# A change to a kernel

A Trainium2 kernel in Tile. Each change is traced through the code before it is run; then its result is given, and at the end why.

## The inputs

From the reference program:

~~~python
D_MODEL = 1024
BATCH = 1
SEQ = 512
DEPTH = 1
CHUNK = 64
Q_BLOCK = 128
POOL_WIDTH = D_MODEL // 2
POOL_WINDOWS = (2, 4, 8, 16)
N_POOL_GROUPS = len(POOL_WINDOWS)
POOL_GROUP = POOL_WIDTH // N_POOL_GROUPS
SB_HEAD_DIM = 64
SB_HEADS = (D_MODEL // 2) // SB_HEAD_DIM
SB_WIDTH = SB_HEADS * SB_HEAD_DIM
IN_WIDTH = POOL_WIDTH + 3 * SB_WIDTH
N_BRANCHES = 2
D_FF = 4 * D_MODEL
RMS_EPS = 1e-6
DEPTH_2 = 2
MIX_WIDTH = D_MODEL
MLA_HEADS = 8
MLA_NOPE_DIM = 64
MLA_ROPE_DIM = 32
MLA_V_DIM = 64
MLA_Q_LORA = 384
MLA_KV_LORA = 256
MLA_WIDTH = MLA_HEADS * MLA_V_DIM
ROPE_THETA = 10000.0
CONV_CH = MIX_WIDTH - MLA_WIDTH
CONV_GROUPS = 8
CONV_K = 31
IN_COLS = MLA_Q_LORA + MLA_KV_LORA + MLA_ROPE_DIM + 2 * CONV_CH
D_FF_2 = 2816
FFN_CONV_K = 3
EPS = 1e-6
_drawn_inputs = setup_inputs
def setup_inputs(seed=0):
    out = dict(first_inputs(seed))
    for name, value in second_inputs(seed + 1).items():
        if name != "x":
            out[name + "_2"] = value
    return out
def setup_inputs(seed=0):
    import zlib
    import numpy as np
    out = dict(_drawn_inputs(seed))
    spreads = {}
    factors = {'g_pre_mix': 2.958,
     'pool_scale': 4.649,
     'b_gate': 8.0,
     'g_post_mix': 3.762,
     'g_pre_mlp': 4.089,
     'g_post_mlp': 4.772,
     'g_mix_2': 8.0,
     'g_q_2': 8.0,
     'g_kv_2': 8.0,
     'b_dw_conv_2': 7.993,
     'g_conv_ln_2': 32.679,
     'b_conv_ln_2': 29.356,
     'g_ffn_2': 7.875,
     'b_dw_ffn_2': 8.0,
     'g_final_2': 7.784}
    for name, (base, spread) in spreads.items():
        noise = np.random.default_rng([zlib.crc32(name.encode()), seed]).standard_normal(out[name].shape)
        drawn = base * np.exp(spread * noise) if base else spread * noise
        out[name] = __import__('jax').numpy.asarray(drawn.astype(out[name].dtype))
    for name, factor in factors.items():
        out[name] = (out[name] * factor).astype(out[name].dtype)
    return out
~~~

## The kernel

This version passes the check below. Parts that the changes do not touch are left out, as marked.

~~~python
import math
from collections import deque
from itertools import zip_longest
import numpy as np
import concourse.bass as bass
import concourse.bacc as bacc
import concourse.tile as tile
from concourse import mybir
from concourse.bass_utils import run_bass_kernel_spmd
from concourse.masks import make_identity
F32 = mybir.dt.float32
FR = mybir.dt.float32r
# ... lines 13 to 16 left out
PSUM = bass.MemoryType.PSUM
P = 128
S = 512
D = 1024
KT = D // P
# ... lines 22 to 24 left out
SBH, SBD = 8, 64
# ... lines 26 to 29 left out
FIRST1 = 4
EARLY = ((0,), (1,), (2,), (3, 4))
HELD = (5,)
GATE_ORDER = (5, 0, 1, 2, 3, 4, 6, 7)
NL = 2
H2 = 8
QL, KVL, ROPE = 384, 256, 32
CONV_K = 31
# ... lines 38 to 44 stand in the diff
BANKS = (("av", 1), ("t", 2), ("mm", 1), ("mm", 1), ("s", 1), ("s", 1))
POOL_BLOCKS = 1
POOL_TAPS = 1
PACE_GLU, PACE_ROPE, PACE_RANK, PACE_HEAD = 4, 1, 2, 2
OUT_TILES = 2
OUT_POOL = (2, 5)
LAG = 5
OUTER_LAG = 1
FILL_FIRST = 8
FILL = (6, 4, 4, 5)
WHOLE = (slice(0, S),)
HALVES = (slice(0, S // 2), slice(S // 2, S))
SCALE2 = 1.0 / math.sqrt(96.0)
UNIT = 8
# ... lines 59 to 64 stand in the diff
        for i in range(0, len(blocks), UNIT):
            units.append(blocks[i : i + UNIT])
    def tiles(name, l, kts, cols):
        return [(name, l, P * k, cols) for k in kts]
    def outer(name, l, nk, colsets):
        return [(name, l, P * k, c) for k in range(nk) for c in colsets]
    k8 = range(KT)
    add(outer("w_in", None, KT, [_span(1536 + P * c) for c in range(4)]))
    for p in range(5):
        if p < 4:
            add(tiles("w_in", None, k8, _span(512 + P * p)))
            add(tiles("w_in", None, k8, _span(1024 + P * p)))
        if p > 0:
            for i in EARLY[p - 1]:
                for half in range(2):
                    add(tiles("w_gate", None, k8, _span(half * D + P * i)))
            add(tiles("w_in", None, k8, _span(P * (p - 1))))
    for i in HELD:
        for half in range(2):
            add(tiles("w_gate", None, k8, _span(half * D + P * i)))
    add([("w_pool_mix", g, 0, _span(0)) for g in range(4)])
    for i in GATE_ORDER:
        late = i not in HELD and not any(i in e for e in EARLY)
        if late:
            add(tiles("w_gate", None, k8, _span(P * i)))
        add(tiles("w_br_pool", None, range(4), _span(P * i)) + tiles("w_br_sb", None, range(4), _span(P * i)))
        if late:
            add(tiles("w_gate", None, k8, _span(D + P * i)))
    for i in range(KT):
        add(tiles("w_out", None, k8, _span(P * i)))
    for c in range(NF1 // CHUNK1):
        fs = list(range(c * CHUNK1, (c + 1) * CHUNK1))
        if c == 0:
            add(outer("w_up", None, KT, [_span(P * f) for f in fs[:FIRST1]]))
            fs = fs[FIRST1:]
        for f in fs:
            add(tiles("w_up", None, k8, _span(P * f)))
        for m in range(KT):
            add(tiles("w_down", None, range(c * CHUNK1, (c + 1) * CHUNK1), _span(P * m)))
    perm = np.concatenate([np.arange(16, 32), np.arange(16)])
    for l in range(NL):
        cr = QL + KVL
        ca, cg = cr + ROPE, cr + ROPE + 512
        add(outer("w_in_2", l, KT, [_span(ca), _span(cg), _span(ca + P), _span(cg + P)]))
        for i in range(2, GLU_EARLY):
            add(tiles("w_in_2", l, k8, _span(ca + P * i)))
            add(tiles("w_in_2", l, k8, _span(cg + P * i)))
        add(tiles("w_in_2", l, k8, np.concatenate([cr + np.arange(32)] * 2 + [cr + perm] * 2)))
        for j in range(2):
            add(tiles("w_in_2", l, k8, _span(QL + P * j)))
        for j in range(3):
            add(tiles("w_in_2", l, k8, _span(P * j)))
        for i in range(GLU_EARLY, 4):
            add(tiles("w_in_2", l, k8, _span(ca + P * i)))
            add(tiles("w_in_2", l, k8, _span(cg + P * i)))
        vcols = np.concatenate([h * P + 64 + np.arange(64) for h in range(H2)])
        add(outer("w_ukv_2", l, 2, [vcols[_span(P * c)] for c in range(4)]))
        for p in range(4):
            kc = np.concatenate([(2 * p + e) * P + np.arange(64) for e in range(2)])
            qe, qo = 2 * p * 96, (2 * p + 1) * 96
            even = np.concatenate([qe + np.arange(64), qe + 64 + np.arange(32), qe + 64 + perm])
            odd = np.concatenate([qo + 64 + np.arange(32), qo + 64 + perm, qo + np.arange(64)])
            add(
                tiles("w_ukv_2", l, range(2), kc)
                + tiles("w_uq_2", l, range(3), even)
                + tiles("w_uq_2", l, range(3), odd)
            )
        for half in range(2):
            for cols in (range(2), range(2, 4), range(4, NYB)) if half == 0 else (range(NYB),):
# ... lines 134 to 159 stand in the diff
        ("pool_scale", None, 512),
        ("b_gate", None, 2 * D),
        ("g_post_mix", None, D),
        ("g_pre_mlp", None, D),
        ("g_post_mlp", None, D),
        ("g_final_2", None, D),
    ]
    for l in range(NL):
        items += [
            ("g_mix_2", l, D),
# ... lines 170 to 175 left out
            ("g_ffn_2", l, D),
            ("w_dw_ffn_2", l, 3 * 2 * FF2),
            ("b_dw_ffn_2", l, 2 * FF2),
# ... lines 179 to 184 left out
def shape_constants():
    inv_freq = (np.float32(1.0) / (np.float32(10000.0) ** (np.arange(0, 32, 2, dtype=np.float32) / np.float32(32)))).astype(np.float32)
    freq = np.zeros(P, np.float32)
    phase = np.full(P, math.pi / 2)
    freq[64:] = np.tile(inv_freq, 4)
    phase[96:112] = math.pi
    phase[112:] = 0.0
    ph_h = np.floor(phase * 1024) / 1024
    cols = [freq, ph_h, phase - ph_h]
    for w in WINDOWS:
        for t in range(16):
            cols.append(np.full(P, w / min(t + 1, w)))
    return np.stack(cols, axis=1).astype(np.float32)
NCONST = 3 + 16 * len(WINDOWS)
def pack_vectors(inputs):
    items, _, n = vector_plan()
    cols = []
    for name, l, size in items:
        v = inputs[name] if l is None else inputs[name][l]
        if v.ndim == 2:
            k, c = v.shape
            cols.append(v.T.reshape(c // P, P, k).transpose(1, 0, 2).reshape(P, -1))
        else:
            cols.append(v.reshape(-1, P).T)
    return np.ascontiguousarray(np.concatenate(cols, axis=1))
def cody(x, bits):
# ... lines 211 to 220 stand in the diff
        self.table, self.table_users = None, []
    def setup(self, ctx):
        tc, nc = self.tc, self.nc
        self.ctx = ctx
        pool = lambda name, bufs=1, **k: ctx.enter_context(tc.tile_pool(name=name, bufs=bufs, **k))
        self.const = pool("const")
        self.wp = pool("wp", 4, reuse_waits="tile")
        self.xp = pool("xp", KT, reuse_waits="tile")
        self.rp = pool("rp", 2, reuse_waits="tile")
        c = self.const
        items, self.off, nv = vector_plan()
        self.vec = c.tile([P, nv], F32, name="vec")
        self.cst = c.tile([P, NCONST], F32, name="cst")
        self.first_gain = c.tile([P, KT], F32, name="g0")
        self.first_loads()
        self.ident = c.tile([P, P], F32, name="ident")
        make_identity(nc, self.ident)
        self.ones = c.tile([P, P], F32, name="ones")
        nc.gpsimd.memset(self.ones, 1.0)
        self.e0 = c.tile([P, 1], F32, name="e0")
        nc.gpsimd.memset(self.e0, 0.0)
        nc.gpsimd.memset(self.e0[0:1, :], 1.0)
        self.te = c.tile([P, S], F32, name="te")
# ... lines 244 to 249 stand in the diff
            nc.gpsimd.memset(t, -math.log(2.0 * n) / 3.0)
            self.lna[n] = t
    def first_loads(self):
        dma = self.nc.sync.dma_start
        dma(out=self.first_gain, in_=self.vec_d[:, 0:KT])
        self.x = []
        for i in range(KT):
            t = self.xp.tile([P, S], F32, name="x")
            dma(out=t, in_=self.xT[i * P : (i + 1) * P, :])
            self.x.append(t)
# ... lines 260 to 262 left out
        dma(out=self.vec, in_=self.vec_d)
        dma(out=self.cst, in_=self.cst_d)
    def load_x(self, eng):
        self.x = []
        for i in range(KT):
            t = self.xp.tile([P, S], F32, name="x")
            eng.dma_start(out=t, in_=self.xT[i * P : (i + 1) * P, :])
            self.x.append(t)
    def v(self, name, l, i, n=1):
        o = self.off[name, l]
        if o == 0:
            return self.first_gain[:, i : i + n]
        return self.vec[:, o + i : o + i + n]
    TABLES = {
# ... lines 277 to 279 left out
        AF.Silu: "silu_and_others",
# ... lines 281 to 285 left out
    def act(self, func, **kw):
        name = self.TABLES[func]
        if name != self.table:
            load = self.nc.scalar.preload_act_table_set(name)
            for ins in self.table_users:
                self.issue_behind(load, ins)
            self.table, self.table_users, self.table_load = name, [], load
        ins = self.nc.scalar.activation(func=func, **kw)
        self.issue_behind(ins, self.table_load)
        self.table_users.append(ins)
        return ins
    def prep(self, u, eng=None):
        nc = self.nc
        n = len(self.plan[u]) * P
# ... lines 300 to 311 stand in the diff
            self.cur += 1
            self.blk = 0
        while self.prepped < min(self.cur + 1 + ahead, len(self.plan)):
            self.prep(self.prepped)
            self.prepped += 1
        hi, lo = self.units[self.cur]
        b = self.blk
        self.blk += n
        assert self.blk <= len(self.plan[self.cur])
        return hi[:, b * P : (b + n) * P], lo[:, b * P : (b + n) * P]
    def mm3(self, ps, wb, xb, start, stop, **kw):
        mm = self.nc.tensor.matmul
        mm(ps, lhsT=wb[0], rhs=xb[0], start=start, stop=False, **kw)
        mm(ps, lhsT=wb[0], rhs=xb[1], start=False, stop=False, **kw)
        mm(ps, lhsT=wb[1], rhs=xb[0], start=False, stop=stop, **kw)
    def proj(self, pool, tag, acts, between=None, ps=None):
        if ps is None:
            ps = pool.tile([P, S], F32, name=tag)
        for k, a in enumerate(acts):
            self.mm3(ps, self.take(), a, k == 0, k == len(acts) - 1)
            if k == LAG and between is not None:
                between()
        return ps
    def proj_steps(self, pool, tag, acts, done):
        ps = pool.tile([P, S], F32, name=tag)
        for k, a in enumerate(acts):
            self.mm3(ps, self.take(), a, k == 0, k == len(acts) - 1)
            if k == len(acts) - 1:
                done(ps)
            yield
    def proj_outer(self, pool, tag, acts, n, parts=WHOLE, between=None):
# ... lines 343 to 348 stand in the diff
        assert n * len(acts) == 4 * UNIT
        w = [self.take(ahead=AHEAD if j < UNIT else 0) for j in range(n * len(acts))]
        for i, cs in enumerate(parts):
            for k, a in enumerate(acts):
                if i == 0 and k == OUTER_LAG and between is not None:
                    between()
                for j, ps in enumerate(pss):
                    self.mm3(ps[:, cs], w[k * n + j], [t[:, cs] for t in a], k == 0 and i == 0, k == len(acts) - 1, skip_group_check=True)
        return pss
    def proj_halves(self, pool, tag, acts, n, done, finish):
        w = [[self.take(ahead=AHEAD if j == 0 and k < UNIT else 2) for k in range(len(acts))] for j in range(n)]
        ready = None
        for cs in HALVES:
            for j in range(n):
                ps = pool.tile([P, S // 2], F32, name=tag)
                for k, a in enumerate(acts):
                    self.mm3(ps, w[j][k], [t[:, cs] for t in a], k == 0, k == len(acts) - 1)
                    if k == LAG and ready is not None:
                        finish(ready)
# ... lines 368 to 370 left out
    def split(self, pool, src, tags, scale=None, lo_eng=None):
        hi, lo = (pool.tile([P, S], FR, name=t) for t in tags)
        self.split_into(hi, lo, src, scale, lo_eng)
        return hi, lo
    def split_into(self, hi, lo, src, scale=None, lo_eng=None):
        nc = self.nc
        if scale is None:
            nc.scalar.copy(out=hi, in_=src)
            self.last_lo = (lo_eng or nc.vector).tensor_tensor(out=lo, in0=src, in1=hi.bitcast(F32), op=ALU.subtract)
# ... lines 380 to 382 left out
    def sq_add(self, acc, src, first, eng=None):
# ... lines 384 to 386 left out
        else:
            sq = self.rp.tile([P, S], F32, name="sq")[:, : src.shape[1]]
            nc.scalar.activation(out=sq, in_=src, func=AF.Square)
            (eng or nc.vector).tensor_tensor(out=acc, in0=acc, in1=sq, op=ALU.add)
    def square(self, src):
        sq = self.rp.tile([P, S], F32, name="sq")[:, : src.shape[1]]
        self.nc.scalar.activation(out=sq, in_=src, func=AF.Square)
        return sq
    def new_acc(self):
        return self.rp.tile([P, S], F32, name="acc", bufs=2)
    def total(self, pp, tag, acc, *more):
        full = pp.tile([P, S], F32, name=tag)
        n = acc.shape[1]
        parts = (acc,) + more
        for i, a in enumerate(parts):
            self.nc.tensor.matmul(full[:, :n], lhsT=self.ones, rhs=a, start=i == 0, stop=i == len(parts) - 1)
        return full[:, :n], full[:, n:]
    def rsqrt(self, out, src, n, dst=None):
        nc = self.nc
        a = (2.0 * n) ** (-1.0 / 3.0)
        self.act(AF.Ln, out=out, in_=src, scale=1.0 / n, bias=self.epst)
        self.act(AF.Exp, out=out, in_=out, scale=-0.5, bias=self.lna[n])
        nc.vector.scalar_tensor_tensor(out=src, in0=src, scalar=n * EPS, in1=out, op0=ALU.add, op1=ALU.mult)
        nc.vector.scalar_tensor_tensor(out=src, in0=src, scalar=-1.0, in1=out, op0=ALU.mult, op1=ALU.mult)
        nc.vector.scalar_tensor_tensor(out=out if dst is None else dst, in0=src, scalar=3.0 * n * a * a, in1=out, op0=ALU.add, op1=ALU.mult)
    def norm_in(self, pool, gname, l, on_pool=KT - 2):
        nc = self.nc
        acc = self.new_acc()
        acts = [tuple(pool.tile([P, S], FR, name=t) for t in ("xh", "xl")) for _ in range(KT)]
        def split(cs=WHOLE[0], produce=None):
            for i in range(KT):
                if produce is not None:
                    produce(i, cs)
# ... lines 420 to 429 stand in the diff
        at = {}
        def norm(pp, tag, cs, *sqs):
            tot, spare = self.total(pp, tag, acc[:, cs], *sqs)
            if scale is not None:
                V.tensor_tensor(out=tot, in0=tot, in1=scale[1][:, cs], op=ALU.mult)
            self.rsqrt(f[:, cs], tot, D, tot)
            if scale is not None:
                V.tensor_tensor(out=tot, in0=tot, in1=scale[0][:, cs], op=ALU.mult)
            at[cs.start] = tot, spare
        def residual(part):
            def add(i, cs):
                fac, spare = at[cs.start]
                V.tensor_tensor(out=spare, in0=part[i][:, cs], in1=fac, op=ALU.mult)
                V.tensor_tensor(out=self.x[i][:, cs], in0=self.x[i][:, cs], in1=spare, op=ALU.add)
            return add
        return norm, residual
    def column(self, pool, pp, tag, row):
        ps = pp.tile([P, S], F32, name=tag)
        for t in range(4):
            self.nc.tensor.matmul(ps[:, t : t + 1], lhsT=row[:, t * P : (t + 1) * P], rhs=self.e0, start=t == 0, stop=t == 3)
# ... lines 450 to 452 left out
    def block1(self):
        tc, nc = self.tc, self.nc
        mm = nc.tensor.matmul
        V, A, G = nc.vector, nc.scalar, nc.gpsimd
        cb1 = tc.tile_pool(name="cb1", bufs=1, reuse_waits="tile")
        c = cb1.__enter__()
        xg = tc.tile_pool(name="xg", bufs=KT, side="right", reuse_waits="tile")
        xgp = xg.__enter__()
        br = tc.tile_pool(name="br", bufs=4, reuse_waits="tile")
        brp = br.__enter__()
        zg_ = tc.tile_pool(name="zg", bufs=2 * sum(map(len, EARLY)) + 4, reuse_waits="tile")
        zgp = zg_.__enter__()
        at = tc.tile_pool(name="at", bufs=1, reuse_waits="tile")
        atp = at.__enter__()
        pt_ = tc.tile_pool(name="pt", bufs=3, reuse_waits="tile")
        pt = pt_.__enter__()
        pp_ = tc.tile_pool(name="pp1", bufs=1, space=PSUM, reuse_waits="tile")
        pp = pp_.__enter__()
# ... lines 471 to 473 left out
            def tile(self, shape, dt, name):
                return pp.tile(shape, dt, name=name, bufs=PB[name])
# ... lines 476 to 479 left out
        G.affine_select(out=tmp[:, P : 2 * P], in_=tmp[:, P : 2 * P], pattern=[[1, P]], compare_op=ALU.is_gt, fill=-BIG, base=0, channel_multiplier=-1)
        mask = c.tile([P, 384], FR, name="mask")
        A.copy(out=mask, in_=tmp)
        tri = self.rp.tile([P, S], F32, name="sq")[:, :P]
        G.memset(tri, -1.0)
        G.affine_select(out=tri, in_=tri, pattern=[[-1, P]], compare_op=ALU.is_ge, fill=0.0, base=0, channel_multiplier=1)
        ntri = c.tile([P, P], FR, name="ntri")
        A.copy(out=ntri, in_=tri)
        none = c.tile([P, P], FR, name="none")
        A.activation(out=none, in_=self.ones, func=AF.Identity, scale=-1.0, bias=0.0)
        identr = c.tile([P, P], FR, name="identr")
        A.copy(out=identr, in_=self.ident)
        acts, split_in, fin = self.norm_in(xgp, "g_pre_mix", None, on_pool=0)
# ... lines 493 to 515 left out
        def split_k(k, qs, res):
            V.tensor_tensor(out=k, in0=k, in1=r, op=ALU.mult)
            for e in range(2):
                me, other = slice(64 * e, 64 * e + 64), slice(64 - 64 * e, 128 - 64 * e)
                kk = atp.tile([P, S], FR, name="kk", bufs=4)
# ... lines 521 to 524 left out
        def scores(h, kk, qh, ql):
# ... lines 526 to 532 left out
            for b, n in (("zC", S), ("zB", 384), ("zA", S)):
# ... lines 534 to 539 left out
                hi = self.xp.tile([P, S], FR, name="x")[:, :n]
                lo = self.xp.tile([P, S], FR, name="x")[:, :n]
# ... lines 542 to 545 left out
        def sums(banks, sp, js):
            for j in js:
                b, c0, q0, n = where[j]
                z = banks[b]
                for part in sp[b]:
                    mm(z[:, c0 : c0 + n], lhsT=ntri, rhs=part[:, c0 : c0 + n], start=False, stop=False, skip_group_check=True)
                for j2 in range(j + 1, 4):
                    b2, c2, q2, n2 = where[j2]
                    d0 = c0 + q2 - q0
                    for i, part in enumerate(sp[b2]):
                        mm(z[:, d0 : d0 + n2], lhsT=none, rhs=part[:, c2 : c2 + n2], start=False, stop=j2 == 3 and i == 1, skip_group_check=True)
        def weigh(banks):
            at_ = {}
            for b, n in (("zA", S), ("zB", 384), ("zC", S)):
                t = pt.tile([P, S], F32, name="pt")[:, :n]
                self.act(AF.Exp, out=t, in_=banks[b][:, :n])
                hi = atp.tile([P, S], FR, name="ph" + b)[:, :n]
                lo = atp.tile([P, S], FR, name="pl" + b)[:, :n]
# ... lines 564 to 616 left out
        with tc.manual_schedule(engines={mybir.EngineType.PE}):
# ... lines 618 to 621 left out
            for t in range(4):
                vt = atp.tile([P, SBH, P], FR, name="v", bufs=4)
                src = vps[t].rearrange("p (h d) -> p h d", d=SBD)
# ... lines 625 to 648 left out
        dp_ = tc.tile_pool(name="dp", bufs=4, reuse_waits="tile")
        dp = dp_.__enter__()
        pp_ = tc.tile_pool(name="pp2", bufs=8, space=PSUM, reuse_waits="tile")
        pp = pp_.__enter__()
# ... lines 653 to 663 left out
        gt = tc.tile_pool(name="gt", bufs=KT, reuse_waits="tile")
# ... lines 665 to 689 left out
        acc = self.new_acc()
        mixg = [brp.tile([P, S], F32, name="oh" if i % 2 else "ol") for i in range(KT)]
        f = self.rp.tile([P, S], F32, name="f", bufs=1)
        def mixed(i, ps, cs=WHOLE[0], add=True):
# ... lines 694 to 704 left out
        xg = tc.tile_pool(name="xg2", bufs=KT, side="right", reuse_waits="tile")
# ... lines 706 to 709 left out
        acts, split_in, fin = self.norm_in(xgp, "g_pre_mlp", None, on_pool=KT)
# ... lines 711 to 721 left out
        ffc = tc.tile_pool(name="ffc", bufs=CHUNK1, reuse_waits="tile")
        fp = ffc.__enter__()
        ff = []
        acc = self.new_acc()
        nch = NF1 // CHUNK1
        for c in range(nch):
            a = []
            pss = up0 if c == 0 else []
# ... lines 730 to 750 left out
        V.tensor_tensor(out=q, in0=r, in1=r, op=ALU.mult)
        q2 = fp.tile([P, S], F32, name="q2", bufs=1)
        V.tensor_tensor(out=q2, in0=q, in1=q, op=ALU.mult)
        late = []
        norm, residual = self.half_norms(acc, f, (q, q2))
        def down(m, ps, cs=WHOLE[0], add=True):
            t = ff[m][:, cs]
            V.tensor_tensor(out=t, in0=t, in1=ps, op=ALU.add)
            if add:
                self.sq_add(acc[:, cs], t, m == 0, G)
            else:
                late.append(self.square(t))
            A.activation(out=t, in_=t, func=AF.Identity, scale=self.v("g_post_mlp", None, m), bias=0.0)
# ... lines 764 to 778 left out
    def _close(self, cm):
        cm.__exit__(None, None, None)
    def rope_tables(self, behind):
        tc, nc = self.tc, self.nc
        V, A, G = nc.vector, nc.scalar, nc.gpsimd
        te, tk = self.te, self.tk
        two_pi = 2.0 * math.pi
        c1 = cody(two_pi, 9)
# ... lines 787 to 791 left out
        hi, lo = te, tk
# ... lines 793 to 798 left out
        self.issue_behind(V.tensor_copy(out=a, in_=pi), behind)
        V.tensor_scalar(out=a, in0=a, scalar1=fr, scalar2=None, op0=ALU.mult)
        first = True
        for b in (20, 10):
# ... lines 803 to 806 left out
            if first:
                V.tensor_scalar(out=hi, in0=d, scalar1=mh, scalar2=ph, op0=ALU.mult, op1=ALU.add)
                V.tensor_scalar(out=lo, in0=d, scalar1=m - mh, scalar2=pl, op0=ALU.mult, op1=ALU.add)
                first = False
# ... lines 811 to 816 left out
        V.tensor_tensor(out=lo, in0=lo, in1=a, op=ALU.add)
        V.tensor_tensor(out=a, in0=hi, in1=lo, op=ALU.add)
# ... lines 819 to 822 left out
        V.tensor_tensor(out=hi, in0=hi, in1=lo, op=ALU.add)
        V.tensor_scalar(out=hi, in0=hi, scalar1=3.1415925, scalar2=-3.1415925, op0=ALU.min, op1=ALU.max)
        self.act(AF.Sin, out=a, in_=hi)
        V.tensor_scalar(out=te, in0=a, scalar1=SCALE2, scalar2=None, op0=ALU.mult)
# ... lines 827 to 829 left out
    def layer2(self, l, carry=None):
        tc, nc = self.tc, self.nc
        mm = nc.tensor.matmul
        V, A, G = nc.vector, nc.scalar, nc.gpsimd
        xg = tc.tile_pool(name="xg", bufs=KT, side="right", reuse_waits="tile")
        xgp = xg.__enter__()
        acts, split_in, fin = self.norm_in(xgp, "g_mix_2", l, on_pool=KT if l == 0 else KT - 2)
        cvp_ = tc.tile_pool(name="cvp", bufs=1, space=PSUM, reuse_waits="tile")
        cvp = cvp_.__enter__()
        pa_ = tc.tile_pool(name="ppa", bufs=7, space=PSUM, reuse_waits="tile")
        pp = pa_.__enter__()
        if carry is None:
            split_in()
            pss = self.proj_outer(pp, "b", acts, 4)
        else:
# ... lines 845 to 849 left out
            pss = self.proj_outer(pp, "b", acts, 4, HALVES, second_half)
            after()
        lp_ = tc.tile_pool(name="lp", bufs=1, reuse_waits="tile")
# ... lines 853 to 871 left out
        V.tensor_tensor(out=pk, in0=pk, in1=self.tk, op=ALU.mult)
        V.tensor_tensor(out=pk, in0=pk, in1=r, op=ALU.mult)
# ... lines 874 to 884 left out
        A.activation(out=r2, in_=r, func=AF.Square)
        def low_rank(n, gname, tag, between=None):
            out = []
            acc = self.new_acc()
            part = pp.tile([P, S], F32, name="b")
# ... lines 890 to 898 left out
        def low_rank_scale(acc, n, dst=None):
            tot, _ = self.total(pp, "b", acc)
# ... lines 901 to 903 left out
            dst = tot if dst is None else dst
# ... lines 905 to 913 left out
        for i in range(GLU_EARLY, 4):
            pa, pg = (pp.tile([P, S], F32, name="b") for _ in range(2))
# ... lines 916 to 932 left out
        for i, (name, n) in enumerate(BANKS):
            banks.append(tc.tile_pool(name=f"p{name}{i}", bufs=n, space=PSUM, reuse_waits="tile"))
# ... lines 935 to 939 left out
            def tile(self, shape, dt, name):
                return bank(name)
# ... lines 942 to 951 left out
        for t in range(4):
                vt = lp.tile([P, H2, P], FR, name="v", bufs=4)
                src = vps[t].rearrange("p (h d) -> p h d", d=64)
# ... lines 955 to 957 left out
        yp_ = tc.tile_pool(name="yp", bufs=NCV, side="right", reuse_waits="tile")
# ... lines 959 to 1014 left out
        def start(pool, tag, i):
            acc = pool.tile([P, S], F32, name=tag)
# ... lines 1017 to 1049 left out
        p3 = lp.tile([P, S], F32, name="cacc3")
# ... lines 1051 to 1053 left out
        V.tensor_tensor(out=us[3], in0=p3, in1=v3, op=ALU.add)
        us[0] = p0
        mu, _ = self.total(cvp, "cv", us[1], us[2], us[0], us[3])
        sqs = []
        for i in range(NCV):
            V.scalar_tensor_tensor(out=us[i], in0=mu, scalar=-1.0 / 512, in1=us[i], op0=ALU.mult, op1=ALU.add)
            sq = lp.tile([P, S], F32, name="pd", bufs=4)
            A.activation(out=sq, in_=us[i], func=AF.Square)
            sqs.append(sq)
        rs, _ = self.total(cvp, "cv", *sqs)
        self.rsqrt(self.rp.tile([P, S], F32, name="f", bufs=1), rs, 512, rs)
        y_part(slice(4, NYB))
        uacts = []
        for i in range(NCV):
            V.tensor_tensor(out=us[i], in0=us[i], in1=rs, op=ALU.mult)
            self.act(AF.Silu, out=us[i], in_=us[i], scale=self.v("g_conv_ln_2", l, i), bias=self.v("b_conv_ln_2", l, i))
            uacts.append(self.split(yp, us[i], ("uh", "ul")))
        for k in range(4):
            for ps in ypss:
                self.mm3(ps, self.take(), uacts[k], False, k == 3)
        for i in range(KT):
            ps = ypss[i] if i < NYB else self.proj(pmm, "mm", yacts + uacts)
            V.tensor_tensor(out=self.x[i], in0=self.x[i], in1=ps, op=ALU.add)
        self._close(yp_)
        self._close(lp_)
        for b in reversed(banks):
            self._close(b)
        self._close(cvp_)
        pp_ = tc.tile_pool(name="ppd", bufs=8, space=PSUM, reuse_waits="tile")
        pp = pp_.__enter__()
        xg = tc.tile_pool(name="xg2", bufs=KT, reuse_waits="tile")
# ... lines 1085 to 1122 stand in the diff
        acc = self.new_acc()
        r = self.rp.tile([P, S], F32, name="f", bufs=1)
        late = []
        def gain(i, cs, add=True):
            x = self.x[i][:, cs]
            if add:
                self.sq_add(acc[:, cs], x, i == 0)
            else:
                late.append(self.square(x))
            A.activation(out=x, in_=x, func=AF.Identity, scale=self.v("g_final_2", None, i), bias=0.0)
        def half(j, ps, cs):
            i = KT - 2 + j
            V.tensor_tensor(out=self.x[i][:, cs], in0=self.x[i][:, cs], in1=ps, op=ALU.add)
            gain(i, cs, cs.start == 0 or j == 0)
        def norm(cs):
            self.rsqrt(r[:, cs], self.total(pp, "b", acc[:, cs], *late)[0], D)
            late.clear()
            for j in range(0, KT, OUT_TILES):
                o = op.tile([P, OUT_TILES, S // 2], F32, name="o")
                for i in range(OUT_TILES):
                    (G if j + i in OUT_POOL else V).tensor_tensor(out=o[:, i, :], in0=self.x[j + i][:, cs], in1=r[:, cs], op=ALU.mult)
                dst = self.outT[j * P : (j + OUT_TILES) * P, cs].rearrange("(i p) s -> p i s", p=P)
                (nc.sync if j // OUT_TILES % 2 else nc.scalar).dma_start(out=dst, in_=o)
        for i in range(KT - 2):
            gain(i, WHOLE[0])
# ... lines 1148 to 1158 stand in the diff
            carry = None
def arrays(inputs):
    inputs = {n: np.asarray(a) for n, a in inputs.items()}
# ... lines 1162 to 1167 stand in the diff
    }
def kernel(**inputs):
    arr = arrays(inputs)
    nc = bacc.Bacc("TRN2", target_bir_lowering=False, num_devices=1, dynamic_dma_scratch_size=4096)
    args = [nc.dram_tensor(n, a.shape, mybir.dt.from_np(a.dtype), kind="ExternalInput").ap() for n, a in arr.items()]
    args.append(nc.dram_tensor("outT", (D, S), F32, kind="ExternalOutput").ap())
    with tile.TileContext(nc) as tc:
        program(tc, *args)
    res = run_bass_kernel_spmd(nc, [arr], core_ids=[0])
    return np.ascontiguousarray(res.results[0]["outT"].T)[None]
~~~

## The check

Each version is built for the chip and then run in the instruction-level simulator with its race detector on. The run must end, and the outputs must be finite and agree with the reference within bounds. A version can fail by a data race, a semaphore race, a deadlock, NaN or inf, wrong values, a read of memory that it has not written, or a refusal by the build. The simulator fills memory that was never written with NaN and refuses most reads of bytes that still belong to an earlier tile. Tile gives a tile its slot at its first write; tiles of one tag take their slots in the order in which the code first writes them, while other ready work may be reordered; a deadlock over slots is found when the kernel is built.

## Change 1, to the kernel above

~~~diff
--- before.py
+++ after.py
@@ -38,7 +38,13 @@
 NCV = 4
 FF2 = 2816
 NF2 = FF2 // P
-CHUNK2 = 11
+CHUNKS2 = (0, 8, 15, 22)
+PLAIN2 = 3
+NDOWN = 3
+SUM_PAIRS = 4
+SUMS = ("S1", "S2", "S3", "S4")
+QUARTERS = ("a11", "a12", "a21", "a22")
+SIDE_FROM, SIDE_STEPS = 24, (2, 3)
 GLU_EARLY = 3
 NYB = 7
 YBANKS = ("s", "s", "t", "t", "av")
@@ -59,6 +65,8 @@
 AHEAD = 3
 def _span(c0, n=P):
     return np.arange(c0, c0 + n)
+def chunks2():
+    return [range(a, b) for a, b in zip(CHUNKS2, CHUNKS2[1:])]
 def weight_plan():
     units = []
     def add(blocks):
@@ -134,26 +142,41 @@
                 add([("w_o_2", l, P * (4 * half + k), _span(P * i)) for k in range(4) for i in cols])
         for i in range(NYB, KT):
             add(tiles("w_o_2", l, k8, _span(P * i)))
-        for c in range(NF2 // CHUNK2):
-            fs = list(range(c * CHUNK2, (c + 1) * CHUNK2))
-            if c == 0:
-                add(outer("w_up_2", l, KT, [_span(P * f + o) for f in fs[:2] for o in (0, FF2)]))
-                fs = fs[2:]
-            for f in fs:
-                add(tiles("w_up_2", l, k8, _span(P * f)))
-                add(tiles("w_up_2", l, k8, _span(FF2 + P * f)))
-            add([("w_down_2", l, P * k, _span(P * m)) for m in range(KT) for k in range(c * CHUNK2, (c + 1) * CHUNK2)])
+        ffn = [("w_up_2", l, P * k, _span(P * f + o)) for k in range(KT) for f in range(PLAIN2) for o in (0, FF2)]
+        for ks in chunks2():
+            quarter = lambda which, f: [(which, l, f, kk) for kk in range(KT // 2)]
+            before = None
+            for f in ks:
+                if f >= PLAIN2:
+                    ffn += quarter("a11", f) + quarter("a12", f)
+                    if before is not None:
+                        ffn += quarter("a22", before)
+                    ffn += quarter("S2", f) + quarter("S1", f)
+                    if before is not None:
+                        ffn += quarter("S4", before)
+                    ffn += quarter("S3", f)
+                    before = f
+            down = [("w_down_2", l, P * k, _span(P * m)) for k in ks for m in range(NDOWN)]
+            ffn += down[:4] + quarter("a22", before) + down[4:8] + quarter("S4", before) + down[8:]
+            ffn += [("w_down_2", l, P * k, _span(P * m)) for m in range(NDOWN, KT) for k in ks]
+        add(ffn)
     return units
 def pack_weights(inputs, plan):
     out = np.zeros((len(plan), P, UNIT * P), np.float32)
     for u, blocks in enumerate(plan):
         for b, (name, l, r0, cols) in enumerate(blocks):
+            if name in QUARTERS + SUMS:
+                continue
             w = inputs[name] if l is None else inputs[name][l]
             c0 = int(cols[0])
             src = w[r0 : r0 + P]
             src = src[:, c0 : c0 + P] if np.array_equal(cols, np.arange(c0, c0 + P)) else src[:, cols]
             out[u, :, b * P : (b + 1) * P] = src
     return out
+def pack_quarters(inputs):
+    w = inputs["w_up_2"].reshape(NL, 2, KT // 2, P, 2, NF2, P)[:, :, :, :, :, PLAIN2:]
+    w = w.transpose(0, 4, 1, 5, 3, 2, 6)
+    return np.ascontiguousarray(w).reshape(NL, 4, NF2 - PLAIN2, P, KT // 2 * P)
 def vector_plan():
     items = [
         ("g_pre_mix", None, D),
@@ -211,10 +234,12 @@
     s = 2.0**bits
     return math.floor(x * s) / s
 class Kern:
-    def __init__(self, tc, xT, w, vec, cst, pos, outT):
+    def __init__(self, tc, xT, w, wq, vec, cst, pos, outT):
         self.tc, self.nc = tc, tc.nc
         self.xT, self.w, self.vec_d, self.cst_d, self.pos_d, self.outT = xT, w, vec, cst, pos, outT
+        self.wq = wq
         self.plan = weight_plan()
+        self.side = deque()
         self.units = {}
         self.prepped = 0
         self.cur, self.blk = 0, 0
@@ -244,6 +269,11 @@
         self.tk = c.tile([P, S], F32, name="tk")
         self.epst = c.tile([P, 1], F32, name="epst")
         nc.gpsimd.memset(self.epst, EPS)
+        self.wneg = {}
+        for l in range(NL):
+            t = c.tile([P, 3 * NF2], F32, name=f"wneg{l}")
+            nc.gpsimd.tensor_scalar(out=t, in0=self.v("w_dw_ffn_2", l, 3 * NF2, 3 * NF2), scalar1=-1.0, scalar2=None, op0=ALU.mult)
+            self.wneg[l] = t
         self.lna = {}
         for n in (D, 512, QL, KVL):
             t = c.tile([P, 1], F32, name=f"lna{n}")
@@ -300,12 +330,64 @@
         raw = self.wp.tile([P, UNIT * P], F32, name="raw", bufs=3)
         hi = self.wp.tile([P, UNIT * P], FR, name="whi")
         lo = self.wp.tile([P, UNIT * P], FR, name="wlo")
-        cuts = (0, n) if eng is None else (0, n // 2, n)
-        for cs in map(slice, cuts, cuts[1:]):
-            nc.sync.dma_start(out=raw[:, cs], in_=self.w[u, :, cs])
+        if eng is None and any(b[0] in QUARTERS + SUMS for b in self.plan[u]):
+            for c0, c1, src in self.sources(u):
+                nc.sync.dma_start(out=raw[:, c0:c1], in_=src)
+            cuts = ((0, n),)
+        else:
+            cuts = ((0, n),) if eng is None else ((0, n // 2), (n // 2, n))
+            for c0, c1 in cuts:
+                nc.sync.dma_start(out=raw[:, c0:c1], in_=self.w[u, :, c0:c1])
+        for cs in (slice(*c) for c in cuts):
             nc.scalar.copy(out=hi[:, cs], in_=raw[:, cs])
             (eng or nc.gpsimd).tensor_tensor(out=lo[:, cs], in0=raw[:, cs], in1=hi[:, cs].bitcast(F32), op=ALU.subtract)
         self.units[u] = (hi, lo)
+        if u >= SIDE_FROM and self.side and u % SIDE_STEPS[self.side[0][0]] == 0:
+            self.side.popleft()[1]()
+    def sources(self, u):
+        out = []
+        for b, (name, l, f, kk) in enumerate(self.plan[u]):
+            if name in QUARTERS:
+                src = self.wq[l, QUARTERS.index(name), f - PLAIN2]
+            elif name in SUMS:
+                reg, i = divmod(f - PLAIN2, SUM_PAIRS)
+                src = self.sum_of[l, name, reg].rearrange("r (x c) -> (r x) c", c=KT // 2 * P)[i * P : (i + 1) * P]
+            else:
+                src = None
+            key = (name, f) if src is not None else None
+            if out and out[-1][0] == key:
+                out[-1][2] = b + 1
+            else:
+                out.append([key, b, b + 1, src, kk])
+        res = []
+        for key, b0, b1, src, k0 in out:
+            if key is None:
+                res.append((b0 * P, b1 * P, self.w[u, :, b0 * P : b1 * P]))
+            else:
+                res.append((b0 * P, b1 * P, src[:, k0 * P : (k0 + b1 - b0) * P]))
+        return res
+    def sums(self, ctx):
+        nc = self.nc
+        pool = ctx.enter_context(self.tc.tile_pool(name="sums", bufs=1, space=bass.MemoryType.DRAM))
+        self.sum_of = {}
+        row = 2048
+        n = NF2 - PLAIN2
+        for l in range(NL):
+            regs = [(i, min(i + SUM_PAIRS, n)) for i in range(0, n, SUM_PAIRS)]
+            quarter = lambda name, r: self.wq[l, QUARTERS.index(name), r[0] : r[1]].rearrange("a p c -> (a p c)").rearrange("(r c) -> r c", c=row)
+            def copy(dst, src):
+                return lambda: nc.scalar.dma_start(out=dst, in_=src)
+            def add(dst, src):
+                return lambda: nc.gpsimd.dma_start(out=dst, in_=src, accum_op=ALU.add, max_dma_last_dim=row)
+            for g, r in enumerate(regs):
+                for name in SUMS:
+                    self.sum_of[l, name, g] = pool.tile([(r[1] - r[0]) * P * KT // 2 * P // row, row], F32, name=f"{name}_{l}_{g}")
+            for first, more in ((("S1", "a21"), "a22"), (("S3", "a11"), "a21"), (("S2", "S1"), "a11"), (("S4", "S2"), "a12")):
+                name, base = first
+                for g, r in enumerate(regs):
+                    self.side.append((l, copy(self.sum_of[l, name, g], self.sum_of[l, base, g] if base in SUMS else quarter(base, r))))
+                for g, r in enumerate(regs):
+                    self.side.append((l, add(self.sum_of[l, name, g], quarter(more, r))))
     def take(self, n=1, ahead=AHEAD):
         if self.blk == len(self.plan[self.cur]):
             self.units.pop(self.cur, None)
@@ -343,6 +425,8 @@
         pss = [pool.tile([P, S], F32, name=tag) for _ in range(n)]
         if len(parts) == 1:
             for k, a in enumerate(acts):
+                if k == OUTER_LAG + 1 and between is not None:
+                    between()
                 for ps in pss:
                     self.mm3(ps, self.take(), a, k == 0, k == len(acts) - 1)
             return pss
@@ -420,10 +504,15 @@
                 x, (hi, lo) = self.x[i][:, cs], acts[i]
                 self.split_into(hi[:, cs], lo[:, cs], x, scale=self.v(gname, l, i))
                 self.sq_add(acc[:, cs], x, i == 0, nc.gpsimd if i < on_pool else nc.vector)
-        def finish(pp, tag):
+        def finish(pp, tag, both=False):
             r = self.rp.tile([P, S], F32, name="r", bufs=1)
-            self.rsqrt(r, self.total(pp, tag, acc)[0], D)
-            return r
+            tot = self.total(pp, tag, acc)[0]
+            if not both:
+                self.rsqrt(r, tot, D)
+                return r
+            self.rsqrt(r, tot, D, tot)
+            nc.scalar.copy(out=r, in_=tot)
+            return r, tot
         return acts, split, finish
     def half_norms(self, acc, f, scale=None):
         V = self.nc.vector
@@ -1085,38 +1174,132 @@
         xgp = xg.__enter__()
         acts, split_in, fin = self.norm_in(xgp, "g_ffn_2", l)
         split_in()
-        ffc = tc.tile_pool(name="ffc", bufs=CHUNK2, reuse_waits="tile")
+        op_ = tc.tile_pool(name="quarters", bufs=1, side="right", reuse_waits="tile")
+        ops = self.quarter_tiles(op_.__enter__())
+        hp_ = tc.tile_pool(name="hp", bufs=1, reuse_waits="tile")
+        hp = hp_.__enter__()
+        rs = []
+        def norms():
+            rs.append(fin(pp, "b", True))
+            self.quarter_inputs(hp, ops, "g_ffn_2", l, rs[0][1])
+        pss = self.proj_outer(pp, "b", acts, 2 * PLAIN2, between=norms)
+        r = rs[0][0]
+        self._close(hp_)
+        self._close(xg)
+        ffc = tc.tile_pool(name="ffc", bufs=max(len(ks) for ks in chunks2()), reuse_waits="tile")
         fp = ffc.__enter__()
-        def conv3(ps, f, tag):
-            V.tensor_tensor(out=ps, in0=ps, in1=r, op=ALU.mult)
-            w3 = self.v("w_dw_ffn_2", l, 3 * f, 3)
+        def conv3(ps, w3, f, tag):
             c = fp.tile([P, S], F32, name=tag, bufs=2)
             A.activation(out=c, in_=ps, func=AF.Identity, scale=w3[:, 1:2], bias=self.v("b_dw_ffn_2", l, f))
             V.scalar_tensor_tensor(out=c[:, 1:], in0=ps[:, : S - 1], scalar=w3[:, 0:1], in1=c[:, 1:], op0=ALU.mult, op1=ALU.add)
             V.scalar_tensor_tensor(out=c[:, : S - 1], in0=ps[:, 1:], scalar=w3[:, 2:3], in1=c[:, : S - 1], op0=ALU.mult, op1=ALU.add)
             return c
-        for c in range(NF2 // CHUNK2):
-            a = []
-            pss = []
-            if c == 0:
-                pss = self.proj_outer(pp, "b", acts, 4)
-                r = fin(pp, "b")
-            for f in range(c * CHUNK2, (c + 1) * CHUNK2):
-                pg, pv = pss[2 * f : 2 * f + 2] if 2 * f < len(pss) else (self.proj(pp, "b", acts), self.proj(pp, "b", acts))
-                cg = conv3(pg, f, "cg")
-                cv = conv3(pv, NF2 + f, "cv")
-                self.act(AF.Silu, out=cg, in_=cg)
-                V.tensor_tensor(out=cg, in0=cg, in1=cv, op=ALU.mult)
-                a.append(self.split(fp, cg, ("ah", "al")))
-            tail = 2 if l == NL - 1 and c == NF2 // CHUNK2 - 1 else 0
-            for m in range(KT - tail):
-                ps = self.proj(pp, "b", a)
-                V.tensor_tensor(out=self.x[m], in0=self.x[m], in1=ps, op=ALU.add)
-            if tail:
-                self.final(pp, a)
+        def unit(f, pg, pv, wv):
+            cg = conv3(pg, self.v("w_dw_ffn_2", l, 3 * f, 3), f, "cg")
+            cv = conv3(pv, wv, NF2 + f, "cv")
+            self.act(AF.Silu, out=pg, in_=cg)
+            V.tensor_tensor(out=pg, in0=pg, in1=cv, op=ALU.mult)
+            return self.split(fp, pg, ("ah", "al"))
+        L, R = HALVES
+        last_chunk = len(chunks2()) - 1
+        with tc.manual_schedule(engines={mybir.EngineType.PE}):
+            for c, ks in enumerate(chunks2()):
+                a = []
+                for f in ks:
+                    if f >= PLAIN2:
+                        break
+                    pg, pv = pss[2 * f : 2 * f + 2]
+                    for ps in (pg, pv):
+                        V.tensor_tensor(out=ps, in0=ps, in1=r, op=ALU.mult)
+                    a.append(unit(f, pg, pv, self.v("w_dw_ffn_2", l, 3 * (NF2 + f), 3)))
+                def snap(ps):
+                    t = fp.tile([P, S // 2], F32, name="snap", bufs=4)
+                    A.copy(out=t, in_=ps)
+                    return t
+                def times(ps, name, start, stop):
+                    hi, lo = ops[name]
+                    for kk in range(KT // 2):
+                        self.mm3(ps, self.take(), (hi[:, kk], lo[:, kk]), start and kk == 0, stop and kk == KT // 2 - 1, skip_group_check=True)
+                def p4(g):
+                    times(g["v"][:, L], "T4", False, True)
+                    V.tensor_tensor(out=g["v"][:, R], in0=g["g"][:, R], in1=g["u3"], op=ALU.add)
+                def p3(g):
+                    times(g["g"][:, R], "B22", False, True)
+                    V.tensor_tensor(out=g["g"][:, R], in0=g["g"][:, R], in1=g["u2"], op=ALU.add)
+                    a.append(unit(g["f"], g["g"], g["v"], self.wneg[l][:, 3 * g["f"] : 3 * g["f"] + 3]))
+                old = None
+                for f in ks:
+                    if f < PLAIN2:
+                        continue
+                    g = {"f": f, "v": pp.tile([P, S], F32, name="b"), "g": pp.tile([P, S], F32, name="b")}
+                    times(g["v"][:, L], "B11", True, False)
+                    u1 = snap(g["v"][:, L])
+                    times(g["g"][:, L], "B21", True, True)
+                    V.tensor_tensor(out=g["g"][:, L], in0=g["g"][:, L], in1=u1, op=ALU.add)
+                    if old is not None:
+                        p4(old)
+                    times(g["v"][:, L], "T2", False, False)
+                    g["u2"] = snap(g["v"][:, L])
+                    times(g["g"][:, R], "T1", False, False)
+                    if old is not None:
+                        p3(old)
+                    times(g["v"][:, L], "T3", False, False)
+                    g["u3"] = snap(g["v"][:, L])
+                    old = g
+                ds = [pp.tile([P, S], F32, name="b") for _ in range(NDOWN)]
+                def down(n0, n1):
+                    for n in range(n0, n1):
+                        k, m = divmod(n, NDOWN)
+                        self.mm3(ds[m], self.take(), a[k], k == 0, k == len(ks) - 1)
+                down(0, 4)
+                p4(old)
+                down(4, 8)
+                p3(old)
+                down(8, NDOWN * len(ks))
+                tail = 2 if l == NL - 1 and c == last_chunk else 0
+                for m in range(KT - tail):
+                    ps = ds[m] if m < NDOWN else self.proj(pp, "b", a)
+                    V.tensor_tensor(out=self.x[m], in0=self.x[m], in1=ps, op=ALU.add)
+                if tail:
+                    self.final(pp, a)
         self._close(ffc)
-        self._close(xg)
+        self._close(op_)
         self._close(pp_)
+    def quarter_tiles(self, pool):
+        names = ("B11", "B21", "T2", "T1", "T3", "T4", "B22")
+        return {n: tuple(pool.tile([P, KT // 2, S // 2], FR, name=n + part) for part in "hl") for n in names}
+    def quarter_inputs(self, pool, ops, gname, l, r):
+        nc = self.nc
+        V, A, G = nc.vector, nc.scalar, nc.gpsimd
+        L, R = HALVES
+        for k in range(0, KT // 2, 2):
+            h = []
+            for k0 in (k, KT // 2 + k):
+                t = pool.tile([P, 2, S], F32, name=f"h{len(h)}")
+                for j in range(2):
+                    V.scalar_tensor_tensor(out=t[:, j], in0=self.x[k0 + j], scalar=self.v(gname, l, k0 + j), in1=r, op0=ALU.mult, op1=ALU.mult)
+                h.append(t)
+            (b11, b12), (b21, b22) = ((t[:, :, L], t[:, :, R]) for t in h)
+            def put(name, src, eng):
+                hi, lo = (t[:, k : k + 2] for t in ops[name])
+                A.copy(out=hi, in_=src)
+                eng.tensor_tensor(out=lo, in0=src, in1=hi.bitcast(F32), op=ALU.subtract)
+            def temp():
+                return pool.tile([P, 2, S // 2], F32, name="t", bufs=3)
+            put("B11", b11, G)
+            put("B21", b21, G)
+            t1 = temp()
+            V.tensor_tensor(out=t1, in0=b11, in1=b12, op=ALU.subtract)
+            t2 = temp()
+            V.scalar_tensor_tensor(out=t2, in0=t1, scalar=-1.0, in1=b22, op0=ALU.mult, op1=ALU.subtract)
+            put("T2", t2, V)
+            put("T1", t1, V)
+            t3 = temp()
+            V.tensor_tensor(out=t3, in0=b22, in1=b12, op=ALU.subtract)
+            put("T3", t3, V)
+            V.scalar_tensor_tensor(out=t2, in0=t2, scalar=-1.0, in1=b21, op0=ALU.mult, op1=ALU.subtract)
+            put("T4", t2, V)
+            put("B22", b22, G)
     def final(self, pp, a):
         nc = self.nc
         V, A, G = nc.vector, nc.scalar, nc.gpsimd
@@ -1148,11 +1331,12 @@
         with self.tc.tile_pool(name="op", bufs=2 * KT // OUT_TILES) as op:
             self.proj_halves(pp, "b", a, 2, half, norm)
             norm(HALVES[1])
-def program(tc, xT, w, vec, cst, pos, outT):
+def program(tc, xT, w, wq, vec, cst, pos, outT):
     from contextlib import ExitStack
     with ExitStack() as ctx:
-        k = Kern(tc, xT, w, vec, cst, pos, outT)
+        k = Kern(tc, xT, w, wq, vec, cst, pos, outT)
         k.setup(ctx)
+        k.sums(ctx)
         carry = k.block1()
         for l in range(NL):
             k.layer2(l, carry)
@@ -1162,6 +1346,7 @@
     return {
         "xT": np.ascontiguousarray(inputs["x"][0].T),
         "w": pack_weights(inputs, weight_plan()),
+        "wq": pack_quarters(inputs),
         "vec": pack_vectors(inputs),
         "cst": shape_constants(),
         "pos": np.ascontiguousarray(inputs["positions_2"]),
~~~

### Trace

1. The diff in order.
   - Constants: `CHUNKS2` gives ranges of 8, 7, 7; `PLAIN2=3`; names for quarters and sums; `SIDE_FROM`, `SIDE_STEPS`.
   - `weight_plan`: one `ffn` list per layer. `pack_weights` skips quarter and sum blocks; `pack_quarters` makes `wq`.
   - `setup`: tiles `wneg0`, `wneg1`.
   - `prep`: per-source DMAs into `raw`, and one side job popped per chosen unit.
   - `sources` and `sums`: DRAM tiles built by copy and accumulate DMAs.
   - `proj_outer`: `between` at k=2. `finish`: optional PSUM copy of the factor.
   - `layer2`: pools `quarters` (right), `hp`, `ffc`; tags `snap`, `cg`, `cv`, `ah`, `al`; PSUM tag `b`; PE manual order.
   - `program` and `arrays`: the new argument `wq`.

2. Layout of `wq`. The reshape is (l, K half, kk, p, gate/value, f, c), and the sliced axis 5 is f. The transpose (0,4,1,5,3,2,6) gives (l, gate/value, K half, f, p, kk, c). The merged index 0..3 is gate-K0, gate-K1, value-K0, value-K1, which are a11, a12, a21, a22. One f is [128, 512], so `src[:, k0*P : ...]` selects kk. The dict order xT, w, wq, vec, cst, pos equals the argument order.

3. Does the seven-product scheme give the right result when the sums are only additions? Code sums: S1=a21+a22, S3=a11+a21, S2=S1+a11, S4=S2+a12. Code inputs: T1=b11-b12; T2=-T1-b22=b12-b11-b22; T3=b22-b12; T4=-T2-b21=b11-b12+b22-b21.
   - v[L]=a11·b11, and g[L]=a12·b21+u1 is gate L.
   - u2=a11b11+(a11+a21+a22)(b12-b11-b22).
   - Gate R=u2+S1(b11-b12)+S4·b22. Coefficients: a11: b11+b12-b11-b22+b22=b12; a12: b22; a21: b12-b11-b22+b11-b12+b22=0; a22 the same, 0. Correct.
   - v[L]=u2+(a11+a21)(b22-b12)+a22·T4. a11: b12-b22+b22-b12=0; a21: -b11; a22: b12-b11-b22+b11-b12+b22-b21=-b21. This is minus value L.
   - v[R]=u3+S1·T1: a11: 0; a21: -b11+b11-b12=-b12; a22: b12-b11-b22+b11-b12=-b22. This is minus value R.
   The negative value is multiplied by `wneg`, built from columns 3*NF2 onward and indexed 3*f, while the bias keeps its sign. The signs agree. The three plain units use the original taps and are multiplied by `r`; the others already carry the factor through `quarter_inputs`.

4. Do the weights arrive in the order of use? At f=3 the plan gives a11, a12, S2, S1, S3, and the code takes B11, B21, T2, T1, T3. At f=4, a22 of 3 follows a12, matching `p4(old)`, and S4 of 3 follows S1, matching `p3(old)`. The end has down[:4], a22, down[4:8], S4, down[8:], the same calls. With NDOWN=3, n up to 7 reads at most a[2], while a already holds 7 or 6 entries. The remaining m rows are m-major. `final` takes m=6,7 in that order, 14 blocks. The plain part has 48 blocks in k, f, o order, as the six tiles are fed.

5. Unit boundaries. The list has 48+19*28+176=756 blocks: 94 full units and one of 4. The final 14 blocks lie in units 92, 93, 94 of the list, so at most three of the four `whi` slots are held and there is nothing further to prepare. In `sources`, adjacent equal keys merge into one run, and None runs read `self.w` at the same block columns. The whole n columns of `raw` are covered.

6. Are the sums written before `prep` reads them? Forty jobs exist per layer (4 sums, 5 regions, copy and add). Layer 0 jobs run at even units 24..102; layer 1 jobs at 105, 108, ..., 222. Block 1 has 49 units before its FFN, 32 for w_up, and at least 32 for w_down whichever chunk size the omitted line gives: 113. Layer 0 adds 28 before its FFN, so that list begins at 141, above 102. It takes 95 units; layer 1's FFN begins at 264, above 222. Every region is therefore complete in traced order. The copy of S2 reads S1 after S1's adds, and S4 reads S2 after S2's adds.

7. Addressing of the DRAM tiles. A region of four is 4*128*512/2048=128 rows, the last of three is 96. Viewed as rows of 512, f number i takes rows i*128..i*128+127, the same flat order as `quarter`. The accumulate is issued from GpSimd, as the Trainium skill's DMA page demands; that page also warns that an accumulate beside another access of the same bytes loses writes. Here copy, add and read all go through one Tile-tracked tile, so each waits for the one before. Names differ per l, sum and region. Row length 2048 keeps to the CCE count.

8. PSUM bits. `times(g["g"][:, L], "B21", True, True)` starts the bank; then T1 writes columns 256..511 with start False. The Trainium skill's PSUM page says a start clears the whole 2 KiB bank's bits, so R is overwritten first and accumulated after. v[L] is started once by B11 and keeps adding through T2, T3, T4. v[R] is written only by the Vector engine, complete before `unit` reads it. Reads between partial products are synchronised by bank, and the same page allows such reads.

9. Operands. Each Vector instruction has at most one PSUM input: g with a snap, x with `tot`, `pg` with `cv`, `pg` with `hi`. GpSimd in `put` sees only h tiles and hi in SBUF. In `rsqrt(r, tot, D, tot)` the last instruction reads tot and r and writes tot, after which ACT copies it into r.

10. Could slots form a cycle under the manual PE order? The outer phase holds 6+1 of 8 banks. Afterwards old and new units hold 4, or 2+3 with `ds`. The plain tiles are freed by ACT and Vector work that needs no later PE instruction. `tot` is freed by `quarter_inputs`, which also needs none. Snaps: u2 and u3 of old plus u1 make 3 of 4, and u3 goes before the new u2. `ah` has 8 slots; chunk 1's first unit reuses a slot whose last reader is a chunk 0 projection, earlier on PE. No cycle results.

11. Space. `quarters` is 14*4 KiB=56, `xg2` 32, `hp` 14. Later `ffc` takes 44 and the final output pool 16. With about 82 for weights, x, rp and constants, the peaks are near 184 and 198 KiB against roughly 220, since the DMA scratch is 4 KiB. Elsewhere only 576 bytes are added. Left pools close in stack order: hp, then xg2, before ffc opens.

12. Weighing. No fault is met. The riskiest access is the read of `sum_of` in `prep`. It is closed by `if u >= SIDE_FROM and self.side and u % SIDE_STEPS[...] == 0`, whose last jobs fall at 102 and 222, ahead of 141 and 264. What remains open is whether the builder accepts the accumulate DMA's form and the small space growth in omitted phases. The forecast is a pass.

Verdict before the run: it passes the check (chance of passing: 82 in 100).

### Result

The version passed the check. It also gave the right result on a Trainium2 chip.

## Why change 1 passed

A near version produced NaN or inf:

~~~text
NonfiniteError: S4_1_0_161 has 65536 nan elements, 100%
~~~

From that version to this one:

~~~diff
--- before.py
+++ after.py
@@ -45,5 +45,5 @@
 SUMS = ("S1", "S2", "S3", "S4")
 QUARTERS = ("a11", "a12", "a21", "a22")
-SIDE_FROM, SIDE_STEP = 24, 4
+SIDE_FROM, SIDE_STEPS = 24, (2, 3)
 GLU_EARLY = 3
 NYB = 7
@@ -343,6 +343,6 @@
             (eng or nc.gpsimd).tensor_tensor(out=lo[:, cs], in0=raw[:, cs], in1=hi[:, cs].bitcast(F32), op=ALU.subtract)
         self.units[u] = (hi, lo)
-        if u >= SIDE_FROM and u % SIDE_STEP == 0 and self.side:
-            self.side.popleft()()
+        if u >= SIDE_FROM and self.side and u % SIDE_STEPS[self.side[0][0]] == 0:
+            self.side.popleft()[1]()
     def sources(self, u):
         out = []
@@ -386,7 +386,7 @@
                 name, base = first
                 for g, r in enumerate(regs):
-                    self.side.append(copy(self.sum_of[l, name, g], self.sum_of[l, base, g] if base in SUMS else quarter(base, r)))
+                    self.side.append((l, copy(self.sum_of[l, name, g], self.sum_of[l, base, g] if base in SUMS else quarter(base, r))))
                 for g, r in enumerate(regs):
-                    self.side.append(add(self.sum_of[l, name, g], quarter(more, r)))
+                    self.side.append((l, add(self.sum_of[l, name, g], quarter(more, r))))
     def take(self, n=1, ahead=AHEAD):
         if self.blk == len(self.plan[self.cur]):
~~~

It could most easily have broken where `prep` reads a sum that a side job has not yet written. The deciding rule comes from the code: a job is issued only inside `prep`, so its place in the unit count fixes whether it precedes the read.

Layer 1's feed-forward list starts at unit 264 if the omitted chunk size of block 1 is a multiple of 8, as is taken below, and later otherwise. Its first `S4` block is number 88 of the list, counted from 0, in unit 275.

With `SIDE_STEP = 4`, the 80 jobs run at units 24, 28, ..., 340. The `S4` copy of layer 1, region 0, is job 70 counted from 0, at unit 304, so the read at 275 meets a DRAM tile never written. The message names `S4_1_0` with 65536 elements, exactly one [128, 512] load, 100% NaN. In layer 0 the same copy falls at 144 and the read at 152. That gives finite but incomplete data, because the add comes at 164, so no NaN appears there.

`u % SIDE_STEPS[self.side[0][0]] == 0` puts layer 0's 40 jobs at 24..102 and layer 1's at 105..222. Those end before lists that start at 141 and 264. The `l` in each tuple selects the step.

The trace in hindsight. The forecast was right. Step 6 decided it: last jobs at 102 and 222, lists starting at 141 and 264. It found the same risk that the near version's message shows. Step 6 rests partly on the omitted chunk size of block 1, but its lower bound of 32 units holds for any chunk that divides the 32 tiles, and a later start only helps. Step 11 rests on an estimated total for weights, x, rp and constants. The result settles both doubts left open in step 12: the builder accepts the accumulate DMA's form, and the space fits in the omitted phases.

To carry over. When DRAM data is produced by jobs issued a few at a time from a weight-prefetch counter, compute the unit of each job and of the first read for every layer, the last layer included, and require copy and add both to come first.
